# Tail of the last down projection: order of the final-norm row transposes, the row sums and the first vector-engine output tile

A Trainium2 kernel in raw Bass, reviewed for correctness before it was run.

## The reference

~~~python
import jax, jax.numpy as jnp
from jax import lax
import numpy as np
D_MODEL = 1024
BATCH = 1
SEQ = 1024
DEPTH = 1
DEC_BATCH = 1
DEC_SEQ = 32
PAST_LEN = 128
CHUNK = 64
HEAD_DIM = 64
D_CONV = D_MODEL // 2
CONV_W = 3
SWA_HEADS = 8
SWA_KV = 2
WINDOW = 128
DSA_HEADS = 8
DSA_KV = 2
TOPK_MAX = 256
IDX_HEADS = 4
IDX_DIM = 64
QBLK = 128
D_FF = 2816
FFN_CONV_W = 3
EPS = 1e-6
NEG = -1e30
SCALE = HEAD_DIM ** -0.5
IDX_SCALE = IDX_DIM ** -0.5
SPLIT_SIZES = [D_CONV, D_CONV, D_CONV,
               SWA_HEADS * HEAD_DIM, SWA_KV * HEAD_DIM, SWA_KV * HEAD_DIM,
               DSA_HEADS * HEAD_DIM, DSA_KV * HEAD_DIM, DSA_KV * HEAD_DIM,
               IDX_HEADS * IDX_DIM, IDX_DIM, IDX_HEADS,
               D_MODEL, D_MODEL, D_MODEL]
SPLIT_POINTS = [int(v) for v in np.cumsum(SPLIT_SIZES)[:-1]]
P_IN = int(sum(SPLIT_SIZES))
kernel_name = 'hybrid_streaming_encoder_step'
def rmsnorm(x, g):
    x32 = x.astype(jnp.float32)
    y = x32 * lax.rsqrt(jnp.mean(x32 * x32, axis=-1, keepdims=True) + EPS)
    return y.astype(x.dtype) * g
def causal_dwconv(u, buf, w):
    T = u.shape[1]
    full = jnp.concatenate([buf.astype(u.dtype), u], axis=1)
    y = full[:, 0:T] * w[0]
    for j in range(1, w.shape[0]):
        y = y + full[:, j:j + T] * w[j]
    return y, full[:, T:]
def sink_softmax(s, sink):
    m = jnp.maximum(jnp.max(s, axis=-1, keepdims=True), sink)
    e = jnp.exp(s - m)
    return e / (jnp.sum(e, axis=-1, keepdims=True) + jnp.exp(sink - m))
def swa_prompt(q, k, v, sinks):
    b, T = q.shape[:2]
    nc = T // CHUNK
    nw = WINDOW // CHUNK
    G = SWA_HEADS // SWA_KV
    pad = ((0, 0), (WINDOW, 0), (0, 0), (0, 0))
    kp = jnp.pad(k, pad).reshape(b, nc + nw, CHUNK, SWA_KV, HEAD_DIM)
    vp = jnp.pad(v, pad).reshape(b, nc + nw, CHUNK, SWA_KV, HEAD_DIM)
    kw = jnp.concatenate([kp[:, j:j + nc] for j in range(nw + 1)], axis=2)
    vw = jnp.concatenate([vp[:, j:j + nc] for j in range(nw + 1)], axis=2)
    slot_off = jnp.arange((nw + 1) * CHUNK) // CHUNK - nw
    valid = (jnp.arange(nc)[:, None] + slot_off[None, :]) >= 0
    qc = q.reshape(b, nc, CHUNK, SWA_KV, G, HEAD_DIM)
    s = jnp.einsum('bcqkgd,bcskd->bckgqs', qc, kw).astype(jnp.float32) * SCALE
    s = jnp.where(valid[None, :, None, None, None, :], s, NEG)
    p = sink_softmax(s, sinks.astype(jnp.float32).reshape(1, 1, SWA_KV, G, 1, 1))
    o = jnp.einsum('bckgqs,bcskd->bcqkgd', p.astype(v.dtype), vw)
    return o.reshape(b, T, SWA_HEADS * HEAD_DIM), k[:, T - WINDOW:], v[:, T - WINDOW:]
def swa_step(q, k, v, k_buf, v_buf, sinks):
    b, T = q.shape[:2]
    G = SWA_HEADS // SWA_KV
    kall = jnp.concatenate([k_buf.astype(k.dtype), k], axis=1)
    vall = jnp.concatenate([v_buf.astype(v.dtype), v], axis=1)
    qg = q.reshape(b, T, SWA_KV, G, HEAD_DIM)
    s = jnp.einsum('bqkgd,bskd->bkgqs', qg, kall).astype(jnp.float32) * SCALE
    p = sink_softmax(s, sinks.astype(jnp.float32).reshape(1, SWA_KV, G, 1, 1))
    o = jnp.einsum('bkgqs,bskd->bqkgd', p.astype(v.dtype), vall)
    n = k_buf.shape[1]
    return o.reshape(b, T, SWA_HEADS * HEAD_DIM), kall[:, -n:], vall[:, -n:]
def select_keys(qi, ki, wi, ok, topk):
    logits = jax.nn.relu(jnp.einsum('bqhd,bsd->bqhs', qi, ki).astype(jnp.float32) * IDX_SCALE)
    score = jnp.einsum('bqhs,bqh->bqs', logits, wi.astype(jnp.float32) * (IDX_HEADS ** -0.5))
    if ok is None:
        _, idx = lax.top_k(score, topk)
        valid = jnp.ones(idx.shape, dtype=bool)
    else:
        okb = jnp.broadcast_to(ok, score.shape)
        _, idx = lax.top_k(jnp.where(okb, score, NEG), topk)
        valid = jnp.take_along_axis(okb, idx, axis=-1)
    return idx, valid
def sparse_attend(q, k, v, idx, valid):
    b, Q = q.shape[:2]
    G = DSA_HEADS // DSA_KV
    kg = jax.vmap(lambda kk, ii: kk[ii])(k, idx)
    vg = jax.vmap(lambda vv, ii: vv[ii])(v, idx)
    qg = q.reshape(b, Q, DSA_KV, G, HEAD_DIM)
    s = jnp.einsum('bqkgd,bqskd->bqkgs', qg, kg).astype(jnp.float32) * SCALE
    s = jnp.where(valid[:, :, None, None, :], s, NEG)
    p = jax.nn.softmax(s, axis=-1)
    o = jnp.einsum('bqkgs,bqskd->bqkgd', p.astype(v.dtype), vg)
    return o.reshape(b, Q, DSA_HEADS * HEAD_DIM)
def dsa_prompt(q, k, v, qi, ki, wi):
    b, T = q.shape[:2]
    nblk = T // QBLK
    topk = min(TOPK_MAX, T // 4)
    key_chunk = jnp.arange(T) // CHUNK
    def to_blocks(a):
        return jnp.moveaxis(a.reshape((b, nblk, QBLK) + a.shape[2:]), 1, 0)
    def block(args):
        qb, qib, wib, bi = args
        t = bi * QBLK + jnp.arange(QBLK)
        ok = key_chunk[None, :] <= (t // CHUNK)[:, None]
        idx, valid = select_keys(qib, ki, wib, ok, topk)
        return sparse_attend(qb, k, v, idx, valid)
    o = lax.map(block, (to_blocks(q), to_blocks(qi), to_blocks(wi), jnp.arange(nblk)))
    return jnp.moveaxis(o, 0, 1).reshape(b, T, DSA_HEADS * HEAD_DIM)
def dsa_step(q, k, v, qi, ki, wi, k_past, v_past, ki_past):
    kall = jnp.concatenate([k_past.astype(k.dtype), k], axis=1)
    vall = jnp.concatenate([v_past.astype(v.dtype), v], axis=1)
    kiall = jnp.concatenate([ki_past.astype(ki.dtype), ki], axis=1)
    topk = min(TOPK_MAX, kall.shape[1] // 4)
    idx, valid = select_keys(qi, kiall, wi, None, topk)
    return sparse_attend(q, kall, vall, idx, valid)
def layer(x, is_prompt, conv_a_buf, swa_k_buf, swa_v_buf, dsa_k_past, dsa_v_past, idx_k_past, ffn_buf,
          norm_mix, w_in, conv_a, w_a_out, attn_sinks, w_swa_o, w_dsa_o, w_out,
          norm_ffn, w_gate, w_up, conv_ffn, w_down):
    b, T, _ = x.shape
    h = rmsnorm(x, norm_mix)
    (a_b, a_c, a_x, qb, kb, vb, qc, kc, vc, qi, ki, wi, g_a, g_b, g_c) = jnp.split(h @ w_in, SPLIT_POINTS, axis=-1)
    y_conv, new_conv_a = causal_dwconv(a_c * a_x, conv_a_buf, conv_a)
    br_a = (a_b * y_conv) @ w_a_out
    qb = qb.reshape(b, T, SWA_HEADS, HEAD_DIM)
    kb = kb.reshape(b, T, SWA_KV, HEAD_DIM)
    vb = vb.reshape(b, T, SWA_KV, HEAD_DIM)
    if is_prompt:
        o_b, new_swa_k, new_swa_v = swa_prompt(qb, kb, vb, attn_sinks)
    else:
        o_b, new_swa_k, new_swa_v = swa_step(qb, kb, vb, swa_k_buf, swa_v_buf, attn_sinks)
    br_b = o_b @ w_swa_o
    qc = qc.reshape(b, T, DSA_HEADS, HEAD_DIM)
    kc = kc.reshape(b, T, DSA_KV, HEAD_DIM)
    vc = vc.reshape(b, T, DSA_KV, HEAD_DIM)
    qi = qi.reshape(b, T, IDX_HEADS, IDX_DIM)
    if is_prompt:
        o_c = dsa_prompt(qc, kc, vc, qi, ki, wi)
    else:
        o_c = dsa_step(qc, kc, vc, qi, ki, wi, dsa_k_past, dsa_v_past, idx_k_past)
    br_c = o_c @ w_dsa_o
    merged = jax.nn.sigmoid(g_a) * br_a + jax.nn.sigmoid(g_b) * br_b + jax.nn.sigmoid(g_c) * br_c
    x = x + merged @ w_out
    h2 = rmsnorm(x, norm_ffn)
    g_conv, new_ffn = causal_dwconv(h2 @ w_gate, ffn_buf, conv_ffn)
    x = x + (jax.nn.silu(g_conv) * (h2 @ w_up)) @ w_down
    return x, new_conv_a, new_swa_k, new_swa_v, kc, vc, ki, new_ffn
def setup_inputs(seed: int = 0) -> dict:
    key = jax.random.key(seed)
    ks = jax.random.split(key, 24)
    def nrm(k, shape, scale):
        return jax.random.normal(k, shape, jnp.float32) * scale
    swa_cache = min(WINDOW, PAST_LEN)
    return {
        'x_prompt': nrm(ks[0], (BATCH, SEQ, D_MODEL), 1.0),
        'x_sample': nrm(ks[1], (DEC_BATCH, DEC_SEQ, D_MODEL), 1.0),
        'state_conv_a': nrm(ks[2], (DEPTH, DEC_BATCH, CONV_W - 1, D_CONV), 0.5),
        'cache_swa_k': nrm(ks[3], (DEPTH, DEC_BATCH, swa_cache, SWA_KV, HEAD_DIM), 1.0),
        'cache_swa_v': nrm(ks[4], (DEPTH, DEC_BATCH, swa_cache, SWA_KV, HEAD_DIM), 1.0),
        'cache_dsa_k': nrm(ks[5], (DEPTH, DEC_BATCH, PAST_LEN, DSA_KV, HEAD_DIM), 1.0),
        'cache_dsa_v': nrm(ks[6], (DEPTH, DEC_BATCH, PAST_LEN, DSA_KV, HEAD_DIM), 1.0),
        'cache_idx_k': nrm(ks[7], (DEPTH, DEC_BATCH, PAST_LEN, IDX_DIM), 1.0),
        'state_ffn_conv': nrm(ks[8], (DEPTH, DEC_BATCH, FFN_CONV_W - 1, D_FF), 1.0),
        'norm_mix': 1.0 + nrm(ks[9], (DEPTH, D_MODEL), 0.1),
        'w_in': nrm(ks[10], (DEPTH, D_MODEL, P_IN), D_MODEL ** -0.5),
        'conv_a': nrm(ks[11], (DEPTH, CONV_W, D_CONV), 0.5),
        'w_a_out': nrm(ks[12], (DEPTH, D_CONV, D_MODEL), D_CONV ** -0.5),
        'attn_sinks': nrm(ks[13], (DEPTH, SWA_HEADS), 0.5),
        'w_swa_o': nrm(ks[14], (DEPTH, SWA_HEADS * HEAD_DIM, D_MODEL), (SWA_HEADS * HEAD_DIM) ** -0.5),
        'w_dsa_o': nrm(ks[15], (DEPTH, DSA_HEADS * HEAD_DIM, D_MODEL), (DSA_HEADS * HEAD_DIM) ** -0.5),
        'w_out': nrm(ks[16], (DEPTH, D_MODEL, D_MODEL), D_MODEL ** -0.5),
        'norm_ffn': 1.0 + nrm(ks[17], (DEPTH, D_MODEL), 0.1),
        'w_gate': nrm(ks[18], (DEPTH, D_MODEL, D_FF), D_MODEL ** -0.5),
        'w_up': nrm(ks[19], (DEPTH, D_MODEL, D_FF), D_MODEL ** -0.5),
        'conv_ffn': nrm(ks[20], (DEPTH, FFN_CONV_W, D_FF), 0.5),
        'w_down': nrm(ks[21], (DEPTH, D_FF, D_MODEL), D_FF ** -0.5),
        'norm_final': 1.0 + nrm(ks[22], (D_MODEL,), 0.1),
    }
def reference(x_prompt, x_sample, state_conv_a, cache_swa_k, cache_swa_v, cache_dsa_k, cache_dsa_v,
              cache_idx_k, state_ffn_conv, norm_mix, w_in, conv_a, w_a_out, attn_sinks, w_swa_o,
              w_dsa_o, w_out, norm_ffn, w_gate, w_up, conv_ffn, w_down, norm_final):
    xp, xs = x_prompt, x_sample
    p_ca, p_sk, p_sv, p_dk, p_dv, p_ik, p_fc = [], [], [], [], [], [], []
    s_ca, s_sk, s_sv, s_dk, s_dv, s_ik, s_fc = [], [], [], [], [], [], []
    for i in range(DEPTH):
        lw = (norm_mix[i], w_in[i], conv_a[i], w_a_out[i], attn_sinks[i], w_swa_o[i], w_dsa_o[i],
              w_out[i], norm_ffn[i], w_gate[i], w_up[i], conv_ffn[i], w_down[i])
        zb_a = jnp.zeros((xp.shape[0], CONV_W - 1, D_CONV), xp.dtype)
        zb_f = jnp.zeros((xp.shape[0], FFN_CONV_W - 1, D_FF), xp.dtype)
        xp, ca, sk, sv, dk, dv, ik, fc = layer(xp, True, zb_a, None, None, None, None, None, zb_f, *lw)
        p_ca.append(ca); p_sk.append(sk); p_sv.append(sv); p_dk.append(dk)
        p_dv.append(dv); p_ik.append(ik); p_fc.append(fc)
        xs, ca, sk, sv, dk, dv, ik, fc = layer(xs, False, state_conv_a[i], cache_swa_k[i], cache_swa_v[i],
                                               cache_dsa_k[i], cache_dsa_v[i], cache_idx_k[i],
                                               state_ffn_conv[i], *lw)
        s_ca.append(ca); s_sk.append(sk); s_sv.append(sv); s_dk.append(dk)
        s_dv.append(dv); s_ik.append(ik); s_fc.append(fc)
    y_prompt = rmsnorm(xp, norm_final)
    y_sample = rmsnorm(xs, norm_final)
    return (y_prompt, y_sample,
            jnp.stack(p_ca), jnp.stack(p_sk), jnp.stack(p_sv), jnp.stack(p_dk), jnp.stack(p_dv),
            jnp.stack(p_ik), jnp.stack(p_fc),
            jnp.stack(s_ca), jnp.stack(s_sk), jnp.stack(s_sv), jnp.stack(s_dk), jnp.stack(s_dv),
            jnp.stack(s_ik), jnp.stack(s_fc))
_drawn_inputs = setup_inputs
def setup_inputs(seed=0):
    import zlib
    import numpy as np
    out = dict(_drawn_inputs(seed))
    spreads = {}
    factors = {'attn_sinks': 45.146}
    for name, (base, spread) in spreads.items():
        noise = np.random.default_rng([zlib.crc32(name.encode()), seed]).standard_normal(out[name].shape)
        drawn = base * np.exp(spread * noise) if base else spread * noise
        out[name] = __import__('jax').numpy.asarray(drawn.astype(out[name].dtype))
    for name, factor in factors.items():
        out[name] = (out[name] * factor).astype(out[name].dtype)
    return out
~~~

## The kernel before

This version passed the check below.

Parts that the change does not touch are left out, as marked.

~~~python
from contextlib import ExitStack, contextmanager
import concourse.bass as bass
from concourse import mybir
ALU = mybir.AluOpType
ACT = mybir.ActivationFunctionType
F32 = mybir.dt.float32
F32R = mybir.dt.float32r
BF16 = mybir.dt.bfloat16
P = 128
D = 1024
KT = D // P
SEQ, DEC = 1024, 32
TOK = SEQ + DEC
BANK = 512
NB = 3
PIECE = TOK // NB
NT = SEQ // P
D_CONV = 512
CT = D_CONV // P
HD = 64
NH, NKV = 8, 2
NJ = NH // NKV
PAST = 128
CHUNK = 64
TOPK, TOPK_S = 256, (PAST + DEC) // 4
IDXH = 4
D_FF = 2816
FT = D_FF // P
DOWN_GROUPS = (5, 6, 5, 6)
EPS = 1e-6
NEG = -1e30
TAKEN = -3.0e38
SCALE = HD ** -0.5
C_AB, C_AC, C_AX = 0, 512, 1024
C_QB, C_KB, C_VB = 1536, 2048, 2176
C_QC, C_KC, C_VC = 2304, 2816, 2944
C_QI, C_KI, C_WI = 3072, 3328, 3392
C_G = 3396
J_IDX = 0
J_A = J_IDX + 4
J_GA = J_A + 3 * CT
J_B = J_GA + KT + 2
J_WG = J_B + NJ + 2
J_GB = J_WG + KT - 2
J_C = J_GB + 2 * KT
J_SG = J_C + NJ + 2
J_BC = J_SG + NB * KT
J_WO = J_BC + KT
J_FFN = J_WO + KT
J_DOWN = {0: J_FFN + 2, 2: J_FFN + 2 + KT}
J_END = J_DOWN[2] + KT
Q_A11, Q_A12, Q_S2, Q_S1, Q_S3, Q_S4, Q_A22 = range(7)
NQ = 7
KH = KT // 2
HALF = TOK // 2
QP = HALF // 2
HALVED = (1, 3)
PAIRS = KT // 2
KD = 3
DOWN_ORDER = (Q_A11, Q_S1, Q_S2, Q_S4, Q_S3, Q_A12, Q_A22)
LATE_ROWS, EARLY_ROWS = range(HALF // P + 1, SEQ // P + 1), range(HALF // P + 1)
V_NORM, V_CA, V_CF = 0, KT, KT + 3 * CT
V_NF = V_CF + 3 * FT
VEC_ROWS = V_NF + KT
S_CA, S_CF = 0, 2 * CT
S_ROWS = S_CF + 2 * FT
N_CA, N_CF = 0, 4 * CT
N_COLS = N_CF + 4 * FT
SEL = [i for i in range(NT) if (i + 1) * P > TOPK]
SEL_AT = {}
# ... lines 71 to 74 left out
SEL_COLS = _at
assert sorted(SEL_AT) == SEL
PACKED = SEL_AT[2]
TILES = (0, 1, 3, 4, 5, 6, 7, 2)
LAST_ROUNDS = {3: (1, 1, 1, 1), 4: (1, 1, 1, 1), 5: (2, 2, 2, 2), 6: (2, 2, 2, 2), 7: (3, 3, 2, 0)}
assert sum(map(sum, LAST_ROUNDS.values())) == TOPK // 8
ROUNDS = ((0, 240), (240, 720), (720, TOK))
SPARSE_ORDER = (0, 1, 4, 5, 6, 7, 3, 2)
MM_US = 0.461e-3
FIRST_SLOTS = {(-1, 0): KT, (-1, 1): 3}
# ... lines 85 to 116 left out
SPARSE_SLOTS = sparse_slots()
def rows_of(i):
    return P if i < NT else DEC
LATE_GATES = list(range(2, KT))
UNITS = KT // 2
STEPS_W = 1 + NT * NKV * 2
EARLY_UNITS = (UNITS, UNITS - 1)
# ... lines 124 to 153 left out
def build(nc, ins, outs):
    with ExitStack() as ctx:
        def sem(name):
            return ctx.enter_context(nc.semaphore(name))
        base = (nc.sbuf_base + 63) // 64 * 64
        UNIT = 4 * TOK
        def place(name, shape, dt, units, extra=0):
            return nc.alloc_sbuf_tensor_at(name, shape, dt, offset=base + int(units * UNIT) + extra)
        H_HI = place("h_hi", [P, KT, TOK], F32R, 0)
        X2 = place("residual", [P, KT, TOK], F32, 0)
        H_LO = place("h_lo", [P, KT, TOK], F32R, 8)
        G_HI = place("h2_hi", [P, KT, TOK], F32R, 8)
        MACC = place("merge_sum", [P, KT, TOK], F32, 16)
        M_HI = place("merged_hi", [P, KT, TOK], F32R, 16)
        HN = place("h_rows", [P, 3, D], F32, 16)
        NG = place("norm_mix_rows", [P, D], F32, 16, 3 * 4 * D)
        XJ = place("x_squares", [P, D], F32, 16, 4 * 4 * D)
        XIN = place("x_rows", [P, NT + 1, D], F32, 24)
        Y = place("y", [P, NT + 1, D], F32, 24)
        XR = place("x_rows_again", [P, NT + 1, D], F32, 24)
        A_HI = place("a_hi", [P, CT, TOK], F32R, 24)
        A_LO = place("a_lo", [P, CT, TOK], F32R, 28)
        QI = place("idx_q_parts", [P, IDXH, TOK], F32R, 16)
        KI = place("idx_k", [P, TOK], F32, 20)
        KI_HI = place("idx_k_hi", [P, TOK], F32R, 21)
        KI_LO = place("idx_k_lo", [P, TOK], F32R, 22)
        WIT = place("idx_w", [IDXH, TOK], F32, 23)
        Q_HI = place("q_hi", [P, NJ, TOK], F32R, 24)
        K_LO0 = place("k_lo0", [P, SEQ], F32R, 29)
        K_HI0 = place("k_hi0", [P, SEQ], F32R, 28)
        Q_LO = place("q_lo", [P, NJ, TOK], F32R, 30)
        O_HI = place("attn_hi", [P, NJ, TOK], F32R, 24)
        O_LO = place("attn_lo", [P, NJ, TOK], F32R, 30)
        O_SUM = place("attn_sum", [P, NJ, TOK], F32, 30)
        G_LO = place("h2_lo", [P, KT, TOK], F32R, 24)
        MASK = place("key_mask", [P, SEL_COLS], F32, 34)
        MASK16 = place("key_mask_16", [P, SEL_COLS], BF16, 34)
        MASK_T = place("key_mask_copy", [P, D], BF16, 38, 14336)
        GATE0 = place("gates_round0", [P, KT, ROUNDS[0][1]], F32, 34, 2 * PACKED)
        assert 2 * PACKED + 4 * KT * ROUNDS[0][1] <= 4 * PACKED
        GATES = place("gates_in_h", [P, 2 * KT, TOK], F32, 0)
        S_SB = place("idx_scores", [P, 2, D], F32, 38, 4608)
        KI_ROWS = place("idx_k_rows", [P, NT + 1, HD], F32, 38, 4608 + 8192)
        M_LO = place("merged_lo", [P, KT, TOK], F32R, 34)
        D_AT = {2: (16, 18), 1: (20, 32), 3: (34, 36), 4: (38, 40)}
        D_RAW = {d: place(f"mix{d}", [P, KH, HALF], F32, low) for d, (_, low) in D_AT.items()}
        D_HI = {d: place(f"mix{d}_hi", [P, KH, HALF], F32R, high) for d, (high, _) in D_AT.items()}
        D_LO = {d: place(f"mix{d}_lo", [P, KH, HALF], F32R, low) for d, (_, low) in D_AT.items()}
        F_AT = (16, 18, 20, 32, 34)
        F_HI = [place(f"ffn_hi{at}", [P, TOK], F32R, at) for at in F_AT]
        F_LO = [place(f"ffn_lo{at}", [P, TOK], F32R, at + 1) for at in F_AT]
        F_RAW = [place(f"ffn{at}", [P, TOK], F32, at + 1) for at in F_AT]
# ... lines 206 to 208 left out
        SPOTS = [int(at * UNIT) + h * UNIT // 2 for at in (14, 15, *range(24, 32), *range(38, 42)) for h in range(2)]
        SPOTS += [42 * UNIT + 3 * 4256, 42 * UNIT + 3 * 4256 + UNIT // 2]
        E_HI, E_LO, E_RAW = {}, {}, {}
# ... lines 212 to 216 left out
        SSQ = place("square_sums", [P, TOK], F32, 16)
        SQ = place("squares", [P, TOK], F32, 17)
        SQ_LAST = place("squares_last", [P, TOK], F32, 33)
        SQ_LATE = place("squares_last_late", [P, HALF], F32, 32)
        XG_A = place("y_columns", [P, KH, TOK], F32, 18)
        XG_B = place("y_columns_late", [P, KH, TOK], F32, 34)
        STATES = place("state_rows_out", [P, P], F32, 22, 3 * 4 * KH * P)
        F_OUT = nc.dram_tensor("ffn_tiles", (FT, P, TOK), F32, kind="Internal").ap()
        V_IN = place("vector_rows", [P, P], F32, 34)
        S_IN = place("state_rows", [P, P], F32, 34, 512)
        T0 = place("t0", [P, TOK + 4], F32, 42)
        T1 = place("t1", [P, TOK + 4], F32, 42, 4256)
        U = place("conv_in", [P, TOK + 4], F32, 42, 2 * 4256)
        T3 = place("t3", [P, TOK + 4], F32, 42, 3 * 4256)
        QS2 = place("sample_idx_q", [P, 2, P], F32, 42, 8704 + 1664)
        WS = place("sample_idx_w", [IDXH, P], F32, 42, 8704 + 2688)
        KSI = place("sample_idx_keys", [P, PAST + DEC], F32, 42, 8704)
        KCI = place("cache_idx_k_rows", [P, P], F32, 42, 8704 + 640)
        V_PARTS = place("v_parts", [P, NT, NKV * P], F32R, 38)
        PT_HI = place("probs_t_hi", [P, 2, BANK], F32R, 38, 8192)
        PT_LO = place("probs_t_lo", [P, 2, BANK], F32R, 38, 8192 + 4096)
        PT_S = place("probs_t_sample", [P, 2, BANK], F32, 38, 8192)
        K_T = place("k_columns", [P, TOK], F32, 38)
        V_T = place("v_columns", [P, TOK], F32, 38, 8192)
        PR = place("probs", [P, 4 * D], F32, 38, 16384)
        LATE = place("late_gates", [P, 2, NB, PIECE], F32, 38, 16384 + 2112)
        K_ROWS = place("k_rows", [P, NT + 1, P], F32, 38, 16384 + 2112)
        V_ROWS = place("v_rows", [P, NT + 1, P], F32, 38, 16384 + 2112 + 4608)
        KC = place("cache_k_rows", [P, P], F32, 38, 16384 + 2112 + 9216)
        KS = place("sample_k", [P, PAST + DEC], F32, 38, 32768)
        QS = place("sample_q", [P, P], F32, 38, 32768 + 640)
        wbase = 42 * UNIT + 4 * 4256
        RAW = place("w_raw", [P, 2, KT, P], F32, 0, wbase)
        WHI = place("w_hi", [P, 2, KT, P], F32R, 0, wbase + 8192)
        WLO = place("w_lo", [P, 2, KT, P], F32R, 0, wbase + 16384)
        WIN = place("w_raw_in_lo", [P, 2, KT, P], F32, 0, wbase + 16384)
        K_HI1 = place("k_hi1", [P, SEQ], F32R, 0, wbase)
        K_LO1 = place("k_lo1", [P, SEQ], F32R, 0, wbase + 4096)
        K_HI, K_LO = (K_HI0, K_HI1), (K_LO0, K_LO1)
# ... lines 256 to 259 left out
        QB = 4 * KH * P
        Q_HI_AT = [wbase + 8192 + QB * q for q in range(4)] + [spare(1, 3), spare(0, 0), spare(0, 1)]
        Q_LO_AT = [wbase + 16384 + QB * q for q in range(4)] + [22 * UNIT + 3 * QB, spare(1, 0), spare(1, 1)]
        WQ_HI = [quarter(f"quarter_hi{q}", F32R, at) for q, at in enumerate(Q_HI_AT)]
        WQ_LO = [quarter(f"quarter_lo{q}", F32R, at) for q, at in enumerate(Q_LO_AT)]
# ... lines 265 to 269 left out
        DB = 4 * KD * P
        DQ_HI, DQ_LO = {}, {}
# ... lines 272 to 277 left out
        DSUM = {Q_S1: quarter("down_sum1", F32, 42 * UNIT + DB * 6, KD * P),
# ... lines 279 to 289 left out
        IDENT = keep("ident", P)
        ONES = keep("ones", 1)
        VEC = keep("vectors", VEC_ROWS + S_ROWS)
        NEW = keep("new_states", N_COLS)
        MASK0 = keep("mask_causal", 2 * P)
        MASKW = keep("mask_window", 2 * P)
        MASK_S = keep("mask_sample", PAST + DEC)
        WI = keep("idx_w_rows", IDXH * (NT + 1))
        SINK = keep("sinks", NH)
        SINK_S = keep("sinks_sample", NKV)
        TOP8 = keep("top8", 24)
        NEG_SINK = keep("sinks_negated", NH + NKV)
        STAT = keep("softmax_stats", 3 * 6 * 2)
        VC = keep("cache_v_rows", P)
        VS = keep("sample_v_rows", P)
        SS = keep("norm_stats", 4 * 12)
# ... lines 306 to 310 left out
        PS = ctx.enter_context(nc.psum_tensor("ps", [P, 8, BANK], F32))
# ... lines 312 to 355 left out
        b_hi, b_ready = sem("halved_hi"), sem("halved_ready")
        pair_sum, pair_hi, pair_lo, pair_done, added = (
            sem(n) for n in ("pair_sum", "pair_hi", "pair_lo", "pair_done", "added"))
        y_t, y_sums, y_var, y_pow, y_rstd = (sem(n) for n in ("y_t", "y_sums", "y_var", "y_pow", "y_rstd"))
        y_columns = sem("y_columns")
# ... lines 361 to 400 left out
        Y_PAIR, Z_PAIR = 0, 2
# ... lines 402 to 417 left out
        SUMS = (Q_S1, Q_S2, Q_S4, Q_S3)
# ... lines 419 to 430 left out
        def pair_to(m, q):
            late = q in (Q_S2, Q_S1, Q_S3, Q_S4)
            tile = 2 * (m % PAIRS) + (q in (Q_S1, Q_S3, Q_A22))
            return X2[:, tile, HALF if late else 0:TOK if late else HALF]
        def xg(j):
            return (XG_A if j < KH else XG_B)[:, j % KH, :]
# ... lines 437 to 441 left out
        Y_BY = {5: "act", 6: "dve", 7: "act", 8: "dve", 0: "act", 1: "dve", 2: "act", 3: "dve", 4: "act"}
        Y_ORDER = list(Y_BY)
        assert sorted(Y_ORDER) == sorted((*LATE_ROWS, *EARLY_ROWS)) and set(Y_ORDER[:len(LATE_ROWS)]) == set(LATE_ROWS)
        def y_banks(i):
            first = (0, 2, 6)[Y_ORDER.index(i) % 3]
            return PS[0:rows_of(i), first:first + 2, :].rearrange("p b n -> p (b n)")
        def y_count(i):
            return Y_BY[i], sum(Y_BY[a] == Y_BY[i] for a in Y_ORDER[:Y_ORDER.index(i) + 1])
        def tile_at(buf, j):
            return buf[:, bass.ds(j, 1), :].rearrange("p a (b n) -> p (a b) n", b=NB)
# ... lines 452 to 524 left out
        X_BATCHES = [(0, 2), (2, 4), (4, 6), (6, NT + 1)]
        R_IDX_C, R_IDX_W, R_IDX_K = 0, 1, 2
        R_B_C, R_B_V = 5, 7
        R_C_C, R_C_V = 10, 14
        TRIPLES = [(0, 4), (4, 8), (8, 9)]
        K_LAST = [(NT - 1, NT + 1)]
        SCORED = [NT, SEL[3], SEL[0], SEL[5], SEL[1], SEL[2], SEL[4]]
        SLOTS = ([(0, t) for t in (5, 6, 7)] + [(m, t) for m in (1, 2) for t in range(KT)]
# ... lines 533 to 535 left out
        SELECTS_A = {5: 5, 6: 1, 7: 5, 8: 5, 9: 1, 10: 5, 11: 4}
        block = ctx.enter_context(nc.Block())
        @block.sync
        def _(sp):
# ... lines 540 to 749 left out
            load_pair(7)
            for i in Y_ORDER:
                eng, count = y_count(i)
                sp.wait_ge(y_ready[eng], count)
# ... lines 754 to 757 left out
        def _(pool):
# ... lines 759 to 978 left out
            for m in range(PAIRS, 2 * PAIRS):
                pair_sums(m)
            for n, rows in enumerate((LATE_ROWS, EARLY_ROWS)):
                a, b = rows[0], rows[-1] + 1
                power((ss[:, 1, a:b], half(P).broadcast_to([P, b - a])), ss[:, 2, a:b], y_var, y_pow, n + 1)
# ... lines 984 to 988 left out
        def _(pe):
# ... lines 990 to 1099 left out
            def sparse_gates():
                for n in range(J_SG, J_BC):
# ... lines 1102 to 1109 left out
                    for t in range(KT):
# ... lines 1111 to 1120 left out
                        yield
            late, sparse = late_gates(), sparse_gates()
            def fill(units):
                for _ in range(units):
                    next(late)
            def fill_sparse(y, c):
                for _ in range(SPARSE_SLOTS[y, c][0]):
# ... lines 1128 to 1237 left out
            def attend_sparse(ps):
# ... lines 1239 to 1241 left out
                for y, pair in enumerate(ps):
                    late = y + 2 < len(ps) and ps[y + 2]["ahead"] == 1
                    if y + 2 < len(ps) and not late:
                        qk(ps[y + 2])
                    for c in range(len(pair["chunks"])):
# ... lines 1247 to 1250 left out
                        elif y > 0:
                            pv(ps[y - 1], len(ps[y - 1]["chunks"]) - 1)
                    if late:
                        qk(ps[y + 2])
                last = ps[-1]
# ... lines 1256 to 1341 left out
            def down_jobs(g):
                nf = DOWN_GROUPS[g]
                for j in range(KT):
                    n, k = J_DOWN[g] + j, j % 2
                    if g == 2 and j == 2:
                        pe.wait_ge(f_out, 2 * (FT - 1) - 1)
                        pe.wait_ge(added, pair_count(PAIRS - 1, Q_A22))
                        transpose(PS[0:N_COLS, 6, 0:P], NEW[:, :], state_t)
                    pe.wait_ge(lo_ready, n)
# ... lines 1351 to 1353 left out
                    if g == 2 and j < 2:
                        pe.wait_ge(added, pair_count(PAIRS - 1, (Q_A12, Q_S4)[j]))
                    for t in range(nf):
                        if j == 0:
                            pe.wait_ge(f_lo, jobs_before(g) + t + 1)
                        for w, x in ((WHI, F_HI[t]), (WHI, F_LO[t]), (WLO, F_HI[t])):
                            for b in range(NB):
                                last = nc.tensor.matmul(
                                    PS[:, NB * k + b, 0:PIECE], w[:, k, t, :], x[:, b * PIECE:(b + 1) * PIECE],
                                    start=t == 0 and w is WHI and x is F_HI[t], stop=t == nf - 1 and w is WLO)
                    last.then_inc(job_done, 1)
            def pair_product(m, q, hi, lo, first=False, ready=None, between=None):
                s, p, pair = m // PAIRS, m % PAIRS, pair_banks(m, q)
                pe.wait_ge(pair_lo, pair_count(m, q))
                for t in range(KD):
                    if p == 0 and ready is not None:
                        pe.wait_ge(*ready(s, t))
                    for w, x in ((DQ_HI[q], hi), (DQ_HI[q], lo), (DQ_LO[q], hi)):
                        for b in range(2):
                            last = nc.tensor.matmul(
                                PS[:, 2 * pair + b, 0:QP], w[:, t * P:(t + 1) * P], x(t, b * QP, (b + 1) * QP),
                                start=first and t == 0 and w is DQ_HI[q] and x is hi,
                                stop=t == KD - 1 and w is DQ_LO[q], skip_group_check=not first)
                    if t == 0 and between:
                        between()
                last.then_inc(pair_done, 1)
            def mixed(d):
                return (lambda t, a, e: E_HI[d][t][:, a:e]), (lambda t, a, e: E_LO[d][t][:, a:e])
            def second(at):
                return (lambda t, a, e: B2_HI[:, t, at + a:at + e]), (lambda t, a, e: B2_LO[:, t, at + a:at + e])
            def down_pairs(s):
                for m in range(PAIRS * s, PAIRS * (s + 1)):
                    p, g = m % PAIRS, HALVED[s]
                    if p < 2:
                        pe.wait_ge(taken[p], evicted(J_DOWN[g - 1] + KT - 2 + p))
                    else:
                        pe.wait_ge(added, pair_count(m - 2, Q_A22) if p == 2 else pair_count(m - 1, Q_A12))
                    pair_product(m, Q_A11, *mixed(0), True, lambda s, t: (b_ready, whole_count(s, t, 0)))
                    if p == 0:
                        pe.wait_ge(taken[1], evicted(J_DOWN[g - 1] + KT - 1))
                    else:
                        pe.wait_ge(added, pair_count(m - 1, Q_S4))
                    pair_product(m, Q_S1, *mixed(1), True, lambda s, t: (d_ready[1], mixed_count(s, t)))
                    pe.wait_ge(added, pair_count(m, Q_A11))
                    pair_product(m, Q_S2, *mixed(2), False, lambda s, t: (d_ready[2], mixed_count(s, t)))
                    pe.wait_ge(added, pair_count(m, Q_S1))
                    pair_product(m, Q_S4, *second(HALF), False, lambda s, t: (b_ready, whole_count(s, t, 1)))
                    pe.wait_ge(added, pair_count(m, Q_S2))
                    pair_product(m, Q_S3, *mixed(3), False, lambda s, t: (d_ready[3], mixed_count(s, t)))
                    if p == 0 and s == 0:
                        pe.wait_ge(f_out, 2 * (FT - 1) - 1)
                    elif p == 0:
                        pe.wait_ge(state_out, 1)
                    else:
                        pe.wait_ge(added, pair_count(m - 2, Q_A22) if p == PAIRS - 1 else pair_count(m - 1, Q_A12))
                    pair_product(m, Q_A12, *second(0), True)
                    pe.wait_ge(added, pair_count(m, Q_S3))
                    pair_product(m, Q_A22, *mixed(4), False, lambda s, t: (d_ready[4], mixed_count(s, t)),
                                 late_sums if m == 2 * PAIRS - 1 else None)
            def late_sums():
                pe.wait_ge(ssq_sum, 2 * KT + 2)
                row_sums(SSQ, LATE_ROWS, 4).then_inc(y_sums, 1)
            def row_sums(squares, rows, bank, first=True, last=True):
                for i in rows:
                    sums = nc.tensor.matmul(PS[0:rows_of(i), bank, i:i + 1], squares[:, i * P:i * P + rows_of(i)],
                                            ONES[:, :], start=first and i == rows[0], stop=last, skip_group_check=True)
                return sums
            def y_rows(i):
                n, r = Y_ORDER.index(i), rows_of(i)
                first = (0, 2, 6)[n % 3]
                if n >= 3:
                    eng, count = y_count(Y_ORDER[n - 3])
                    pe.wait_ge(y_ready[eng], count)
                for j in range(KT):
                    transpose(PS[0:r, first + j // 4, (j % 4) * P:(j % 4 + 1) * P],
                              xg(j)[:, i * P:i * P + r], y_t if j == KT - 1 else None)
            down_jobs(0)
            down_pairs(0)
            down_jobs(2)
            down_pairs(1)
            pe.wait_ge(y_columns, KT)
            y_rows(Y_ORDER[0])
            pe.wait_ge(ssq_sum, 2 * KT + 3)
            row_sums(SSQ, EARLY_ROWS, 5, last=False)
            pe.wait_ge(res_sq, 2 * KT + 2)
            row_sums(SQ_LAST, EARLY_ROWS, 5, first=False).then_inc(y_sums, 1)
            pe.wait_ge(added, pair_count(2 * PAIRS - 1, Q_A22))
            for i in Y_ORDER[1:]:
                if i == EARLY_ROWS[0]:
                    pe.wait_ge(y_columns, KT + 2)
                y_rows(i)
        @block.scalar
        def _(act):
            def copy(out, in_):
                return nc.scalar.activation(out, in_, ACT.Copy)
            def split(n0, i, k, raw=RAW, tiles=KT):
                act.wait_ge(raw_full[k], 32 * (n0 // 2 + i + k))
                if not (isinstance(i, int) and n0 + 2 * i + k <= 2):
                    act.wait_ge(job_done, n0 + 2 * i + k - 2)
                copy(WHI[:, k, 0:tiles, :], raw[:, k, 0:tiles, :]).then_inc(hi_ready, 1)
            def split_half(q, part):
                k, n, tiles = q % 2, J_SG + q, slice(KT // 2 * part, KT // 2 * (part + 1))
                if part == 0:
                    act.wait_ge(raw_half[k], 16 * (q // 2))
                    act.wait_ge(half_done, q - 1)
                else:
                    act.wait_ge(raw_full[k], 32 * evicted(n))
                    act.wait_ge(job_done, n - 2)
                copy(WHI[:, k, tiles, :], WIN[:, k, tiles, :]).then_inc(hi_half if part == 0 else hi_ready, 1)
            def following(n0, i, k, raw=RAW, tiles=KT):
                split(n0, i, 1, raw, tiles) if k == 0 else split(n0, i + 1, 0, raw, tiles)
            def done(n0, i, k):
                act.wait_ge(job_done, n0 + 2 * i + k)
            def h_high(i):
                r = rows_of(i)
                act.wait_ge(h_t, i + 1)
                src = PS[:, 2 * (i % 3):2 * (i % 3) + 2, :].rearrange("p b (j t) -> p (b j) t", t=P)
                copy(H_HI[:, :, i * P:i * P + r], src[:, :, 0:r]).then_inc(h_hi, 1)
            for i in range(NT + 1):
                r = rows_of(i)
                act.wait_ge(x_in[i], 16)
                if i >= 1:
                    act.wait_ge(x_sq, i)
                else:
                    act.wait_ge(ss_clear, 1)
                nc.scalar.activation(XJ[0:r, :], XIN[0:r, i, :], ACT.Square,
                                     accum_out=ss[0:r, 0, i:i + 1]).then_inc(x_sq, 1)
                if i >= 5:
                    h_high(i - 5)
            for i in range(NT - 4, NT + 1):
                h_high(i)
            act.wait_ge(tables_t, 1)
            copy(VEC[:, 0:VEC_ROWS], PS[:, 6, 0:VEC_ROWS])
            copy(VEC[:, VEC_ROWS:VEC_ROWS + S_ROWS], PS[:, 6, P:P + S_ROWS]).then_inc(tables_ready, 1)
            split(0, 0, 1)
            for n in range(1, J_A):
                i, k = n // 2, n % 2
                following(J_IDX, i, k)
                done(J_IDX, i, k)
                if n < 3:
                    for p0 in (0, HD):
                        rows = slice(p0, p0 + HD)
                        last = nc.scalar.mul(tokens(QI[rows, 2 * (n - 1) + p0 // HD, :]),
                                             PS[rows, NB * k:NB * k + NB, 0:PIECE], SCALE)
                    last.then_inc(idx_hi, 1)
                else:
                    nc.scalar.mul(tokens(WIT[:, :]), PS[HD:HD + IDXH, NB * k:NB * k + NB, 0:PIECE], IDXH ** -0.5)
                    copy(tokens(KI[0:HD, :]), group(k, HD))
                    copy(tokens(KI_HI[HD:P, :]), group(k, HD))
                    copy(tokens(KI_HI[0:HD, :]), group(k, HD)).then_inc(idx_hi, 1)
            def idx_relus(m):
                if m == 0:
                    act.wait_ge(rows_t, R_IDX_C + 1)
                    act.wait_ge(tables_ready, 1)
                    copy(KSI[:, 0:PAST], PS[:, 6, 0:PAST]).then_inc(rows_out, 1)
                    act.wait_ge(rows_t, R_IDX_W + 1)
                    w0 = IDXH * SEL[0]
                    copy(WI[:, w0:IDXH * (NT + 1)], PS[:, 7, w0:IDXH * (NT + 1)]).then_inc(rows_out, 1)
                for c, _ in idx_steps(m):
                    i = SCORED[c // IDXH]
                    n = (i + 1) * P if i < NT else PAST + DEC
                    act.wait_ge(idx_s, c + 1)
                    if c >= 2:
                        act.wait_ge(idx_sum, c - 1)
                    src = PS[:, 6:8, :].rearrange("p b n -> p (b n)")[:, 0:n]
                    nc.scalar.activation(S_SB[:, c % 2, 0:n], src, ACT.Relu).then_inc(idx_relu, 1)
                if m == 5:
                    for y, (a, b) in enumerate(TRIPLES):
                        act.wait_ge(rows_t, R_IDX_K + y + 1)
# ... lines 1523 to 1915 left out
            for m in range(PAIRS, 2 * PAIRS):
                if m == PAIRS:
                    pair_high(m, *DOWN_ORDER[4:])
                for i, q in enumerate(DOWN_ORDER):
                    if m < 2 * PAIRS - 1:
                        pair_high(m + 1, q)
                    if m > PAIRS and i < 4:
                        j = 2 * (m - 1 - PAIRS) + i // 2
                        if i % 2 == 0:
                            act.wait_ge(added, pair_count(m - 1, Q_A22))
                            act.wait_ge(ssq_sum, j + (KT + 2))
                            square(j)
                        else:
                            column(j)
            last = 2 * PAIRS - 1
            act.wait_ge(added, pair_count(last, Q_S4))
            act.wait_ge(ssq_sum, 2 * KT)
            square(KT - 2, SQ, HALF, TOK)
            column(KT - 2, HALF, TOK)
            act.wait_ge(added, pair_count(last, Q_S3))
            nc.scalar.activation(SQ_LATE[:, :], X2[:, KT - 1, HALF:TOK], ACT.Square).then_inc(res_sq, 1)
            column(KT - 1, HALF, TOK)
            act.wait_ge(added, pair_count(last, Q_A12))
            square(KT - 2, SQ, 0, HALF)
            column(KT - 2, 0, HALF)
            act.wait_ge(added, pair_count(last, Q_A22))
            square(KT - 1, SQ_LAST, 0, HALF)
            for i in (i for i in Y_ORDER if Y_BY[i] == "act"):
                act.wait_ge(y_rstd, 1 if i in LATE_ROWS else 2)
                act.wait_ge(y_t, Y_ORDER.index(i) + 1)
                nc.scalar.activation(Y[0:rows_of(i), i, :], y_banks(i), ACT.Copy,
                                     scale=ss[0:rows_of(i), 2, i:i + 1]).then_inc(y_ready["act"], 1)
        @block.vector
        def _(dve):
            step = Steps(dve, vector_step)
            V_ = nc.vector
# ... lines 1952 to 2284 left out
            def attend(ps):
# ... lines 2286 to 2297 left out
                for y, pair in enumerate(ps):
# ... lines 2299 to 2302 left out
                    else:
                        early = after and after["ahead"] == 2
                        if early:
                            invert(after, 0)
                            invert(after, 1)
# ... lines 2308 to 2310 left out
                        for c in range(max(count, 4)):
                            if c < count:
                                pt_low(pair, c)
                            if c == 0 and y > 0 and ps[y - 1]["last"]:
                                output(ps[y - 1])
                            if c <= 1 and after and not early:
                                invert(after, c)
                            at = 2 * pair["g"] + pair["half"]
# ... lines 2319 to 2489 left out
            def add(m, q):
                dve.wait_ge(pair_done, pair_count(m, q))
                if q in (Q_A12, Q_S3, Q_S4):
                    dve.wait_ge(added, pair_count(m, {Q_A12: Q_A11, Q_S3: Q_S1, Q_S4: Q_S2}[q]))
                to = halves(pair_to(m, q))
                V_.tensor_tensor(to, bank_pair(pair_banks(m, q)), to, ALU.add).then_inc(added, 1)
            def down_add(g, j):
                dve.wait_ge(job_done, J_DOWN[g] + j)
                V_.tensor_tensor(tile_at(X2, j), group(j % 2), tile_at(X2, j), ALU.add).then_inc(taken[j % 2], 1)
            def down_jobs(g):
                s = g // 2
                if g == 2:
                    dve.wait_ge(added, pair_count(PAIRS - 1, Q_A22))
                for j in range(KT):
                    n = J_DOWN[g] + j + 1
# ... lines 2505 to 2534 left out
            def scales(rows, n):
                a, b = rows[0], rows[-1] + 1
                dve.wait_ge(y_var, n)
                rsqrt(P, ss[:, 1, a:b], ss[:, 2, a:b], y_pow, n).then_inc(y_rstd, 1)
            def y_rows(i):
                r = rows_of(i)
                dve.wait_ge(y_rstd, 1 if i in LATE_ROWS else 2)
                dve.wait_ge(y_t, Y_ORDER.index(i) + 1)
                V_.tensor_scalar(Y[0:r, i, :], y_banks(i), ss[0:r, 2, i:i + 1], None,
                                 ALU.mult).then_inc(y_ready["dve"], 1)
# ... lines 2545 to 2596 left out
            gate_first(1)
            up_last(1)
            quarter_low(2, Q_A11, Q_A12)
            gate_last(1)
            quarter_low(2, Q_S2, Q_S1, Q_S3)
            for f in range(2, FT):
                dve.wait_ge(conv_ready, f - 1)
                dve.wait_ge(f_stored, 32 * (f - 1))
                conv(f - 1)
                if f == 2:
                    quarter_low(f, Q_S4)
                quarter_low(f, Q_A22)
                more = f + 1 < FT
                if more:
                    quarter_low(f + 1, Q_A11)
                gate_first(f)
                if f == 2:
                    scale_silu(1)
                tile_out(f - 1)
                if more:
                    quarter_low(f + 1, Q_A12)
                if f < 5:
                    up_last(f)
                if more:
                    quarter_low(f + 1, Q_S2, Q_S1)
                if f > 4:
                    up_last(f)
                if more:
                    quarter_low(f + 1, Q_S3)
                else:
                    down_low(J_DOWN[0], DOWN_GROUPS[0])
                    tile_low(0, 0)
                gate_last(f)
                if more:
                    quarter_low(f + 1, Q_S4)
            for t in range(1, DOWN_GROUPS[0]):
                tile_low(0, t)
            down_low(J_DOWN[0] + 1, DOWN_GROUPS[0])
            dve.wait_ge(conv_ready, FT - 1)
            dve.wait_ge(f_stored, 32 * (FT - 1))
            conv(FT - 1)
            down_add(0, 0)
            down_low(J_DOWN[0] + 2, DOWN_GROUPS[0])
            tile_out(FT - 1)
            down_jobs(0)
            for k in range(2):
                dve.wait_ge(taken[k], evicted(J_DOWN[0] + KT - 2 + k))
            for m in range(PAIRS):
                for i, q in enumerate(DOWN_ORDER):
                    add(m, q)
                    following_lows(m, i)
                    if i in (2, 5) and 0 < m and 2 * (m - 1) + i // 5 < DOWN_GROUPS[2]:
                        tile_low(2, 2 * (m - 1) + i // 5)
                    if m == PAIRS - 1 and q == Q_A12:
                        down_low(J_DOWN[2], DOWN_GROUPS[2])
            down_jobs(2)
            for k in range(2):
                dve.wait_ge(taken[k], evicted(J_DOWN[2] + KT - 2 + k))
            dve.wait_ge(job_done, J_END - 1)
            last = 2 * PAIRS - 1
            for m in range(PAIRS, 2 * PAIRS):
                for i, q in enumerate(DOWN_ORDER):
                    if m == last and q == Q_A12:
                        square_sum(KT - 2, SQ[:, HALF:TOK], HALF, TOK)
                        square_sum(KT - 1, SQ_LATE[:, :], HALF, TOK)
                    if m == last and q == Q_A22:
                        dve.wait_ge(y_sums, 1)
                        variance(LATE_ROWS, 4)
                        square_sum(KT, SQ[:, 0:HALF], 0, HALF)
                        scales(LATE_ROWS, 1)
                    add(m, q)
                    following_lows(m, i)
                    if m == PAIRS and i == 5:
                        V_.memset(SSQ[:, :], 0.0).then_inc(ssq_sum, 1)
                        V_.memset(SQ_LAST[:, HALF:EARLY_ROWS[-1] * P + P], 0.0)
                    if m > PAIRS and i in (1, 2 if m == last else 3):
                        square_sum(2 * (m - 1 - PAIRS) + i // 2)
            dve.wait_ge(added, pair_count(last, Q_A22))
            dve.wait_ge(y_columns, KT + 1)
            V_.tensor_scalar(xg(KT - 1)[:, 0:HALF], X2[:, KT - 1, 0:HALF], vec_at(KT - 1, V_NF), None,
                             ALU.mult).then_inc(y_columns, 1)
            dve.wait_ge(y_sums, 2)
            variance(EARLY_ROWS, 5)
            late, early = ([i for i in rows if Y_BY[i] == "dve"] for rows in (Y_ORDER[:len(LATE_ROWS)], Y_ORDER[len(LATE_ROWS):]))
            y_rows(late[0])
            scales(EARLY_ROWS, 2)
            for i in (*late[1:], *early):
                y_rows(i)
_INS = ["x_prompt", "x_sample", "state_conv_a", "cache_swa_k", "cache_swa_v", "cache_dsa_k", "cache_dsa_v",
        "cache_idx_k", "state_ffn_conv", "norm_mix", "w_in", "conv_a", "w_a_out", "attn_sinks", "w_swa_o",
        "w_dsa_o", "w_out", "norm_ffn", "w_gate", "w_up", "conv_ffn", "w_down", "norm_final"]
_OUTS = [(1, SEQ, D), (1, DEC, D),
         (1, 1, 2, D_CONV), (1, 1, P, NKV, HD), (1, 1, P, NKV, HD), (1, 1, SEQ, NKV, HD), (1, 1, SEQ, NKV, HD),
         (1, 1, SEQ, HD), (1, 1, 2, D_FF),
         (1, 1, 2, D_CONV), (1, 1, P, NKV, HD), (1, 1, P, NKV, HD), (1, 1, DEC, NKV, HD), (1, 1, DEC, NKV, HD),
         (1, 1, DEC, HD), (1, 1, 2, D_FF)]
def kernel(**inputs):
    import numpy as _np
    import concourse.bacc as _bacc
    from concourse import mybir as _mybir
    from concourse.bass_utils import run_bass_kernel_spmd as _run
    nc = _bacc.Bacc("TRN2", target_bir_lowering=False, num_devices=1, dynamic_dma_scratch_size=4096)
    arrays, ins = {}, {}
    for name in _INS:
        a = _np.ascontiguousarray(inputs[name])
        arrays[f"in_{name}"] = a
        ins[name] = nc.dram_tensor(f"in_{name}", a.shape, _mybir.dt.from_np(a.dtype), kind="ExternalInput").ap()
    outs = [nc.dram_tensor(f"out_{i}", shape, _mybir.dt.float32, kind="ExternalOutput").ap()
            for i, shape in enumerate(_OUTS)]
    build(nc, ins, outs)
    r = _run(nc, [arrays], core_ids=[0])
    return tuple(r.results[0][f"out_{i}"] for i in range(len(_OUTS)))
~~~

## The change

The tail finishes the down projection, transposes the scaled columns back to rows, and scales each row tile by its reciprocal norm. The change lets TensorE transpose the second late row tile as soon as its two PSUM banks are free, before the early-row square sums arrive. VectorE likewise writes its first late row tile before it waits for the early sums. This should fill idle time on both engines without changing any arithmetic.

~~~diff
--- before.py
+++ after.py
@@ -1432,14 +1432,16 @@
             down_jobs(2)
             down_pairs(1)
             pe.wait_ge(y_columns, KT)
             y_rows(Y_ORDER[0])
+            pe.wait_ge(added, pair_count(2 * PAIRS - 1, Q_A12))
+            y_rows(Y_ORDER[1])
             pe.wait_ge(ssq_sum, 2 * KT + 3)
             row_sums(SSQ, EARLY_ROWS, 5, last=False)
             pe.wait_ge(res_sq, 2 * KT + 2)
             row_sums(SQ_LAST, EARLY_ROWS, 5, first=False).then_inc(y_sums, 1)
             pe.wait_ge(added, pair_count(2 * PAIRS - 1, Q_A22))
-            for i in Y_ORDER[1:]:
+            for i in Y_ORDER[2:]:
                 if i == EARLY_ROWS[0]:
                     pe.wait_ge(y_columns, KT + 2)
                 y_rows(i)
         @block.scalar
@@ -2674,12 +2676,12 @@
             dve.wait_ge(added, pair_count(last, Q_A22))
             dve.wait_ge(y_columns, KT + 1)
             V_.tensor_scalar(xg(KT - 1)[:, 0:HALF], X2[:, KT - 1, 0:HALF], vec_at(KT - 1, V_NF), None,
                              ALU.mult).then_inc(y_columns, 1)
+            late, early = ([i for i in rows if Y_BY[i] == "dve"] for rows in (Y_ORDER[:len(LATE_ROWS)], Y_ORDER[len(LATE_ROWS):]))
+            y_rows(late[0])
             dve.wait_ge(y_sums, 2)
             variance(EARLY_ROWS, 5)
-            late, early = ([i for i in rows if Y_BY[i] == "dve"] for rows in (Y_ORDER[:len(LATE_ROWS)], Y_ORDER[len(LATE_ROWS):]))
-            y_rows(late[0])
             scales(EARLY_ROWS, 2)
             for i in (*late[1:], *early):
                 y_rows(i)
 _INS = ["x_prompt", "x_sample", "state_conv_a", "cache_swa_k", "cache_swa_v", "cache_dsa_k", "cache_dsa_v",
~~~

## The check

The check is the build for the chip, then a run in the instruction-level simulator with its race detector on. The run must end, and the outputs must be finite and agree with the reference within bounds. The ways it can end:

A. it passes
B. a data race: two accesses to the same memory (SBUF, PSUM or DRAM) that nothing orders, a PSUM bank conflict among them
C. a semaphore race: a wait that different increments can meet, or an increment or clear that is not ordered with a wait and can change what the wait sees
D. deadlock or hang: instructions wait on each other for ever, whether the build finds the cycle, the simulator stops, or the run times out
E. NaN or inf turns up in an output or on the way
F. wrong values: finite, but they differ from the reference by more than the check allows
G. a read of memory that was never written or still holds another tile's data, or an access out of bounds
H. the build refuses the kernel: no space, an operand or instruction that the hardware rules do not allow, or a check of the builder such as low-precision accumulation
I. the chip stops the program with an error

## The review, before the run

**PSUM banks 2 and 3, the riskiest place.** `y_rows(Y_ORDER[1])` has n = 1, so it writes banks 2–3 and has no `y_ready` wait of its own. The old code reached it after `added` for `Q_A22` of the last pair; now it needs only `Q_A12`. `pair_banks` is not shown, so its layout has to be inferred from the waits in `down_pairs`.
- At p = 0, `Q_A11` waits `taken[0]` (job banks 0–2) and takes pair 0. `Q_S1` waits `taken[1]` (banks 3–5) and takes pair 2 (`Z_PAIR`). `Q_A12` waits `f_out` or `state_out`, which belong to bank 6, and takes pair 3.
- At p = 1, `Q_A11` must leave pairs 0, 2 and 3 alone, so it takes pair 1.
- At p = 3, `Q_A11` waits for `Q_A12` of m−1, so the accumulating chain A11, S2, S3, A22 is in banks 6–7. `Q_A12` waits for `Q_A22` of m−2 (p = 1), so it is in banks 2–3.

The last user of banks 2–3 is therefore `Q_A12` of m = 7, read by `add(7, Q_A12)`. The new `pe.wait_ge(added, pair_count(2 * PAIRS - 1, Q_A12))` orders exactly that read. `add(7, Q_A22)` may still be reading banks 6–7, which are different banks. The third tile uses 6–7 and stays behind the `Q_A22` wait.

**Other banks.** `variance(LATE_ROWS, 4)` reads bank 4, and the early row sums write bank 5. The sums left open with `last=False` are still followed only by the `SQ_LAST` sums in that bank. The fifth tile reuses banks 2–3 and waits for `y_ready["dve"]` ≥ 1, which is still row 6.

**Transpose inputs.** `Y_ORDER[1]` is row tile 6, columns 768–895, above HALF = 528. `y_columns` ≥ KT covers six full columns plus the late halves of columns 6 and 7. Row 5 already depended on the same wait. The later `column(KT - 2, 0, HALF)` and the VectorE write touch only columns 0–527.

**Counts.** `y_t` still rises in `Y_ORDER`: row 5 gives 1, row 6 gives 2. Slicing from `Y_ORDER[2:]` neither repeats nor drops a tile. Row 0, at index 4, still meets the `KT + 2` wait. `y_ready["dve"]` keeps the order 6, 8, 1, 3, so the stores on `sp` match. `added`, `y_t` and `y_rstd` each have one incrementing engine here.

**Deadlock.** VectorE now waits for `y_t` ≥ 2 before `y_sums` ≥ 2. TensorE reaches that `y_t` after `y_columns` = KT and `added` for `Q_A12`. VectorE issues that add before `y_sums` 1 and long before the moved `y_rows`. The `KT + 2` increment that TensorE needs later is issued before it too. ScalarE's last square needs only `added` for `Q_A22`, already issued. There is no cycle.

**Scale values.** `y_rows(6)` reads `ss[:, 2, 6]`, and `y_rstd` ≥ 1 follows `scales(LATE_ROWS, 1)`. The early pass works on columns 0–4 of the statistics, so moving it after the read cannot disturb column 6.

**Y buffer reuse.** Row 6 of `Y` lies at about units 29.8–30.8, over old mixed-tile `SPOTS`. Their last readers are TensorE products, which precede the row-6 transposes in TensorE's program order, so `y_t` ≥ 2 covers them. `SQ_LATE` (units 32–32.5) and `SQ_LAST` (unit 33) lie outside row 6. VectorE has waited for `y_columns` ≥ KT + 1, so ScalarE's only earlier work that may remain is the `SQ_LAST` square.

**Build and numerics.** No new operand shape, dtype or allocation appears. The moved generator assignment still precedes every use of `late` and `early`. The arithmetic of each tile is unchanged.

The place that deserves the least trust is the unseen `pair_banks` at p = 3. The surrounding waits force the same answer, and the old code's early use of banks 0–1 agrees with it.

Chances: A 93%, B 3%, C 1%, D 1%, E 0.3%, F 0.7%, G 0.5%, H 0.3%, I 0.2%.

Forecast: A.

## The result

The version passed the check. It also gave the right result on a Trainium2 chip.

## An earlier try

An earlier version of this change failed with a data race:

~~~text
PsumBankConflict: PSUM bank conflict (core 0): PE WRITE(ps) and the earlier DVE READ(ps) both use PSUM bank 2, partitions 0-31, and nothing orders them: the earlier instruction is DVE instruction #2005 and engine PE is only synchronized with DVE instructions through #2004. Two engines may not access one 2048-byte PSUM bank within the same 32-partition quadrant at the same time, reads included and whether or not their bytes overlap (here partitions 0-127 on DVE and 0-127 on PE): the bank is one single-ported RAM per partition and the hardware does not arbitrate. On trn2 the NEFF runs to completion and NRT reports TRAINIUM_NC_ERROR_TYPE_PSUM_COLLISION (NRT_EXEC_COMPLETED_WITH_ERR, code 1004), a colliding read can return corrupted data and a colliding Activation or DVE write is mostly dropped; measured for every pairing of a PE write, an Activation read or write and a DVE read or write in one block, clean across quadrants and across banks. Order the two with a semaphore wait, or put them on different banks. (neuron-cc's scheduler fences such pairs, in a pass concourse does not run; Tile serializes the accesses to each PSUM bank.)
[cut]
~~~

From that version to this one:

~~~diff
--- before.py
+++ after.py
@@ -1426,20 +1426,21 @@
                     pe.wait_ge(y_ready[eng], count)
                 for j in range(KT):
                     transpose(PS[0:r, first + j // 4, (j % 4) * P:(j % 4 + 1) * P],
                               xg(j)[:, i * P:i * P + r], y_t if j == KT - 1 else None)
             down_jobs(0)
             down_pairs(0)
             down_jobs(2)
             down_pairs(1)
             pe.wait_ge(y_columns, KT)
-            for i in Y_ORDER[:2]:
-                y_rows(i)
+            y_rows(Y_ORDER[0])
+            pe.wait_ge(added, pair_count(2 * PAIRS - 1, Q_A12))
+            y_rows(Y_ORDER[1])
             pe.wait_ge(ssq_sum, 2 * KT + 3)
             row_sums(SSQ, EARLY_ROWS, 5, last=False)
             pe.wait_ge(res_sq, 2 * KT + 2)
             row_sums(SQ_LAST, EARLY_ROWS, 5, first=False).then_inc(y_sums, 1)
             pe.wait_ge(added, pair_count(2 * PAIRS - 1, Q_A22))
             for i in Y_ORDER[2:]:
                 if i == EARLY_ROWS[0]:
                     pe.wait_ge(y_columns, KT + 2)
                 y_rows(i)
~~~

## Which parts matter

Each of these was run through the same check:

- the change without its part at lines 1436 to 1436 (from `pe.wait_ge(ssq_sum, 2 * KT + 3)`) of the kernel before: deadlocked ("DeadlockException: Deadlock detected! / simulate(): machine quiescent with 6 timeline(s) still parked — deadlock: /   core 0 I-1246: parked on SemWait { wait: SyncWait { sync_type: semaphore, id: 245, ant_name: Some("y_ready_act"), wait_mode: sem_ge_imm, wait_value: Some(5), wait_reg: None }, receive_overhead_ns: 0 }")
- the change without its part at lines 1441 to 1441 (from `for i in Y_ORDER[1:]:`) of the kernel before: failed with a data race ("PsumBankConflict: PSUM bank conflict (core 0): PE WRITE(ps) and the earlier DVE READ(ps) both use PSUM bank 2, partitions 0-31, and nothing orders them: the earlier instruction is DVE instruction #2015 and engine PE is only synchronized with DVE instructions through #2013. Two engines may not access one 2048-byte PSUM bank within the same 32-partition quadrant at the same time, reads included and whether or not their bytes overlap (here partitions 0-127 on DVE and 0-127 on PE): the bank is one single-ported RAM per partition and the hardware does not arb")
- the change without its part at lines 2678 to 2681 (from `dve.wait_ge(y_sums, 2)`) of the kernel before: passed the check

## Why

**Banks 2–3, old reader against new writer.** Row 6 is `Y_ORDER[1]`, so `y_rows` gives it `first = 2`, banks 2–3. Its index is below 3, so it has no `y_ready` wait of its own. Before the change, the wait on `added` for `Q_A22` of the last pair stood in front of it.

Now `pe.wait_ge(added, pair_count(2 * PAIRS - 1, Q_A12))` stands there. VectorE's `add` reads the PSUM pair and raises `added` in the same instruction, so the wait puts TensorE's write after that read.

The earlier try decides this point. It ran `y_rows` over `Y_ORDER[:2]` without that wait and failed with a conflict on bank 2, "PE WRITE(ps) and the earlier DVE READ(ps)". Its printed difference from the final version is this part of the TensorE block only. The wait on `y_columns` follows ScalarE's progress through `Q_S3` and does not cover the `Q_A12` add.

**Why `Q_A12` is enough.** `pair_banks` is not printed. The last pair's `Q_A12` cannot share the chain of `Q_A11` and `Q_A22`, which is still open. It cannot share the banks of `Q_S4` or `Q_S3` either, whose adds it does not wait for. Banks 0–1 were already written by the first row tile in the old passing version, with no wait for that add. Of the rest, the earlier try's conflict on bank 2, gone once the `Q_A12` wait stands, points to 2–3 for `Q_A12`. Had the `Q_A22` chain been in banks 2–3, its add would still be unordered with the new write; the final run reported no such race. The third tile, in 6–7, remains behind the `Q_A22` wait.

**Each row tile exactly once.** The insertion and `for i in Y_ORDER[2:]:` belong together, and both halves were tested.

- Without the insertion, row 6 is never transposed. In code order, `sp`'s store loop comes first, TensorE's tail next and ScalarE's output loop after it. TensorE then raises `y_t` eight times. ScalarE's row 4 has index 8 and waits for `y_t` ≥ 9. `sp` waits for the fifth `y_ready["act"]` (rows 5, 7, 0, 2, 4). So `sp` waits for ScalarE, which waits for TensorE. The tool names `y_ready_act` at 5; the other parked timelines are not printed.
- Without the slice change, row 6 is transposed twice. The second write goes into banks 2–3 with no wait on VectorE's read, which the first `y_t` increment of row 6 released. The run reports a DVE read and a PE write on bank 2, which fits.

**Reuse afterwards.** The fifth tile, row 0, returns to banks 2–3 and waits for `y_ready["dve"]` ≥ 1, set by row 6's output. The statistics use banks 4 and 5, which no row tile takes.

**VectorE's earlier output.** Row 6 is scaled by `ss[:, 2, 6]`, which `scales(LATE_ROWS, 1)` produces before `y_rstd` 1. The early statistics fill columns 0–4. VectorE now waits for `y_t` ≥ 2 before `y_sums` ≥ 2, and TensorE reaches that `y_t` first. The run without this move passed, so the move is not needed for correctness.

**Not settled.** Not run: the VectorE move with the old TensorE order; the new transposes held behind `Q_A22` instead of `Q_A12`. No timing is shown, so whether either move saves time is open.

## On a chip

The version also gave the right result on a Trainium2 chip, as the result states. Per the skill page on PSUM, the hardware does not arbitrate two engines on one bank and quadrant, so ordering has to come from semaphores; one right run does not show that every engine timing is covered, and that part rests on the waits in the code and the race detector.

## The review in hindsight

The forecast was right, and the step that decided it was working out the banks of an unprinted function from the waits around it: "The last user of banks 2–3 is therefore `Q_A12` of m = 7, read by `add(7, Q_A12)`." The earlier try then showed a DVE read on bank 2 as the hazard, which the new wait removes.

The review also checked that "Slicing from `Y_ORDER[2:]` neither repeats nor drops a tile". The two runs with one half left out show what each slip costs: a deadlock for a dropped tile and a bank conflict for a repeated one.

One argument was stronger than stated. The review said that the old code's early use of banks 0–1 "agrees with" the layout. The waits at p = 3 alone do not pin `Q_A12`: `added` has by then passed the previous pair, which leaves both banks 0–1 and 2–3 free. The old passing version, which wrote 0–1 before any wait that covers the last pair's `Q_A12` add, is what excludes 0–1. This does not change the conclusion.

## What to carry to other kernels

When a PSUM write is moved ahead of a wait, list the last access, read or write, that each other engine makes to each bank it touches and check that a wait still covers it; the skill page on PSUM says that bank and quadrant, not address, is the unit to guard. When one trip is pulled out of a loop, shorten the loop in the same edit and recount the semaphore: here one trip too few starved the last wait, and one too many rewrote a bank with no wait on its reader.
